# A change to a kernel

A Trainium2 kernel in raw Bass. Each change is traced through the code before it is run; then its result is given, and at the end why.

## The inputs

From the reference program:

~~~python
D_MODEL = 1024
BATCH = 1
SEQ = 256
DEPTH = 2
N_A_LAYERS = DEPTH // 2
N_B_LAYERS = DEPTH - N_A_LAYERS
POOL_WINDOWS = (2, 4, 8, 16)
N_POOL_GROUPS = len(POOL_WINDOWS)
POOL_GROUP = D_MODEL // N_POOL_GROUPS
HEAD_DIM = 64
N_HEADS = D_MODEL // HEAD_DIM
MOBA_BLOCK = 256
MOBA_TOPK = 3
Q_BLOCK = 128
NUM_BUCKETS = 32
MAX_DISTANCE = 128
D_FF = -(-8 * D_MODEL // (3 * 256)) * 256
EPS = 1e-6
DEPTH_2 = 1
F32 = jnp.float32
RMS_EPS = 1e-6
N_ATTN_HEADS = 8
ATTN_HEAD_DIM = 64
ATTN_W = N_ATTN_HEADS * ATTN_HEAD_DIM
IDX_HEADS = 16
IDX_DIM = 32
IDX_Q = IDX_HEADS * IDX_DIM
TOPK_MAX = 256
Q_BLOCK_2 = 64
N_BUCKETS = 32
RWKV_HEADS = 8
RWKV_HEAD = 64
RWKV_W = RWKV_HEADS * RWKV_HEAD
DECAY_LORA = 64
ICLR_LORA = 64
GATE_LORA = 128
RWKV_IN = 3 * RWKV_W + DECAY_LORA + ICLR_LORA + GATE_LORA
GN_EPS = 64e-5
RWKV_START = 3 * ATTN_W + IDX_Q + IDX_DIM + IDX_HEADS
N_IN = RWKV_START + RWKV_IN + 2 * D_MODEL
N_EXPERTS = 64
N_GROUPS = 8
TOPK_GROUPS = 4
MOE_TOPK = 8
def setup_inputs(seed=0):
    out = dict(first_inputs(seed))
    for name, value in second_inputs(seed + 1).items():
        if name != "x":
            out[name + "_2"] = value
    return out
def setup_inputs(seed=0):
    import zlib
    import numpy as np
    out = dict(_drawn_inputs(seed))
    spreads = {}
    factors = {'norm1_g_2': 2.681,
     'k_k_2': 47.576,
     'k_a_2': 4.667,
     'lnx_g_2': 30.829,
     'lnx_b_2': 23.595,
     'final_g_2': 7.565,
     'norm2_g_2': 4.289}
    for name, (base, spread) in spreads.items():
        noise = np.random.default_rng([zlib.crc32(name.encode()), seed]).standard_normal(out[name].shape)
        drawn = base * np.exp(spread * noise) if base else spread * noise
        out[name] = jnp.asarray(drawn.astype(out[name].dtype))
    for name, factor in factors.items():
        out[name] = (out[name] * factor).astype(out[name].dtype)
    return out
~~~

## The kernel

This version passes the check below. Parts that the changes do not touch are left out, as marked.

~~~python
import math
from contextlib import ExitStack
import numpy as np
import concourse.bass as bass
from concourse import mybir
F32 = mybir.dt.float32
BF16 = mybir.dt.bfloat16
F32R = mybir.dt.float32r
I32 = mybir.dt.int32
ALU = mybir.AluOpType
ACT = mybir.ActivationFunctionType
AX_X = mybir.AxisListType.X
P = 128
T = 256
TB = T // P
D = 1024
KC = D // P
D_FF = 2816
FFN_CHUNKS = D_FF // P
HEADS_1, HEADS_2, HEAD = 16, 8, 64
ATTN_W = HEADS_2 * HEAD
AC = ATTN_W // P
IDX_HEADS, IDX_DIM, TOP_KEYS = 16, 32, 64
# ... lines 24 to 26 left out
CH = 64
# ... lines 28 to 32 left out
SHIFTS = 32
MASKED = -1e30
TAKEN = -3e38
TILE = KC * P
SLOT = 3 * TILE
RING = 11
S_FFN1 = 0
S_KVQ = S_FFN1 + FFN_CHUNKS
S_ADA = S_KVQ + 8
S_O = S_ADA + 16
S_FFN2 = S_O + 3
# ... lines 44 to 51 stand in the diff
UNIT = KC * 2 * EXPERT_FF + 2 * D
GATE_UP = KC * 2 * EXPERT_FF
UNITS = 4
CAP = 64
PAIRS = EXPERTS // 2
QUADS = EXPERTS // 4
SHARED_GATE_UP = {0: {2: 0}, 1: {2: 1}}
# ... lines 59 to 115 left out
def build(nc, xT, vec, consts, selector, inv_count, pool_w, ws, rel, lora, router, router_bias, experts, out):
    bias_line = nc.dram_tensor("bias_line", (HEADS_1 + HEADS_2, SHIFTS, 2 * T), F32, kind="Internal").ap()
    dense_rows = nc.dram_tensor("dense_rows", (EXPERTS, T), F32, kind="Internal").ap()
    with ExitStack() as ctx:
        def sb(name, shape, dt=F32):
            return ctx.enter_context(nc.sbuf_tensor(name, shape, dt))
        def sem(name):
            return ctx.enter_context(nc.semaphore(name))
        ring_at = -(-nc.sbuf_base // 32) * 32
        ring = sb("ring", [P, RING * SLOT])
        scr_at = -(-nc.sbuf_base // 32) * 32
# ... lines 127 to 139 left out
        banks = ctx.enter_context(nc.psum_tensor("banks", [P, 8, 512], F32))
        B = [banks[:, i, :] for i in range(8)]
        def view(lo, *dims, base=scr):
            n = int(np.prod(dims))
            v = base[:, lo:lo + n]
            if len(dims) == 2:
                return v.rearrange("p (a b) -> p a b", a=dims[0])
            if len(dims) == 3:
                return v.rearrange("p (a b c) -> p a b c", a=dims[0], b=dims[1])
            return v
        def rounded(name, at, cols):
            return nc.alloc_sbuf_tensor_at(name, [P, cols], F32R, offset=at)[:]
        def slot(n):
            return ring[:, PLACE[n] * SLOT:(PLACE[n] + 1) * SLOT]
# ... lines 154 to 171 left out
        slot_lo = [rounded(f"slot_lo{q}", ring_at + 4 * SLOT * q, SLOT) for q in range(RING)]
        hq = sq
        ex, pts = view(2048, 3, 384), view(3200, 2, 384)
        nmax, rsum, rrec = small[:, 2:8], small[:, 8:14], small[:, 14:20]
        q1, k1, v1, bias1 = view(4352, KC, T), view(6400, KC, T), view(8448, TB, D), view(10496, HEADS_1, T)
        kv_hi = rounded("kv_hi", scr_at + 4 * 4352, KC * T).rearrange("p (c t) -> p c t", c=KC)
        kv_lo = rounded("kv_lo", scr_at, KC * T).rearrange("p (c t) -> p c t", c=KC)
        hq_hi = slot_lo[PLACE[S_KVQ + 1]][:, 0:KC * T].rearrange("p (c t) -> p c t", c=KC)
        hq_lo = h_lo
        v_hi = [rounded(f"v_hi{q}", scr_at + 4 * at, 2 * TILE) for q, at in enumerate((6400, 10496))]
        v_lo = [rounded(f"v_lo{g}", ring_at + 4 * (SLOT * PLACE[S_KVQ] + 2 * TILE * g), 2 * TILE) for g in range(KC // 2)]
        kq_hi = [slot_lo[PLACE[S_KVQ]][:, q * TILE:(q + 1) * TILE] for q in range(3)]
        csil, csig = small[:, 20:28], small[:, 28:36]
        modrow = view(12032, 3, 512)
        line_sb, sel_sb = view(13952, 2 * T), view(0, 2 * T)
# ... lines 187 to 198 stand in the diff
        b5, b3, b4, b1, b2, b6 = (spare(at, AC, T) for at in (3584, 6656, 7680, 12288, 13312, 14336))
        m_ab, m_lev = spare(4608, NCH * AC, CH), spare(5632, NCH * AC, CH)
        vt, bt, kt = (spare(8704 + 1024 * i, NCH * AC, CH) for i in range(3))
        loraw = spare(10752, 2 * ATTN_W)
        m_ak, m_rb, m_rk, inv = (view(2048 + 1024 * i, NCH * AC, CH) for i in range(4))
        f0, f1 = (view(2048 + 1024 * i, AC, T) for i in range(2))
        inv_t, xm = view(6432, NCH * AC, CH), view(7456, NCH * AC, CH)
        gst, rhs_u, u_sb = view(8480, 2, AC, CH), view(8992, AC, CH), view(9248, AC, CH)
        p_end = small[:, 40:56].rearrange("p (a b) -> p a b", a=AC)
        mixed, mixed_r = view(6432, KC, T), view(4096, KC, T)
        score_e, choice, grp8, gsum, gtop, gwork, cwork, sel_e, den = (
            view(6432, TB, EXPERTS), view(6560, TB, EXPERTS), view(6688, TB, GROUPS, 8), view(6816, TB, GROUPS), view(6832, TB, 8),
            view(6848, TB, GROUPS), view(6864, TB, EXPERTS), view(6992, TB, EXPERTS), view(7120, TB))
        mask_e, rank_e, dense_e = view(7122, TB, EXPERTS), view(7250, TB, EXPERTS), view(7378, TB, EXPERTS)
        routerw, rbias = view(10030, KC, EXPERTS), view(10542, EXPERTS)
        beyond, flag = small[:, 58:59], small[:, 59:60].bitcast(I32)
        def unit(u):
            lo = (7, 9, 0, 2)[u] * SLOT
# ... lines 217 to 232 left out
        weighted = view(9216, 2, T)
        landed = [sem(f"weights_landed{i}") for i in range(RING)]
        w_used = sem("weights_used")
        x_loaded, vec_loaded, const_loaded, sel_loaded, pool_loaded = (sem(s) for s in ("x_loaded", "vec_loaded", "const_loaded", "sel_loaded", "pool_loaded"))
        sq_ready, ss_ready, rt_ready, h_ready, x_ready = (sem(s) for s in ("sq_ready", "ss_ready", "rt_ready", "h_ready", "x_ready"))
        ones_ready, line_ready, line_copied, line_stored, bias_loaded = (sem(s) for s in ("ones_ready", "line_ready", "line_copied", "line_stored", "bias_loaded"))
        pool_d, pool_y = sem("pool_d"), sem("pool_y")
        gu_ready, sig_ready, act_ready = sem("gu_ready"), sem("sig_ready"), sem("act_ready")
        proj_ready, proj_used, res_ready = sem("proj_ready"), sem("proj_used"), sem("res_ready")
        s_ready, s_used, max_ready, exp_ready, p_ready, pt_ready, pts_ready, o_ready, o_copied = (
            sem(s) for s in ("s_ready", "s_used", "max_ready", "exp_ready", "p_ready", "pt_ready", "pts_ready", "o_ready", "o_copied"))
        csig_ready, csil_ready, mod_copied, mod_turned, mod_ready = (
            sem(s) for s in ("csig_ready", "csil_ready", "mod_copied", "mod_turned", "mod_ready"))
# ... lines 246 to 255 stand in the diff
            sem(n) for n in ("rhs_ready", "rhs_copied", "u_ready", "u_copied", "g_ready", "state_ready", "y_ready", "y_copied"))
        gn_sum, gn_sq, gn_var, gn_rt, rw_ready = (sem(n) for n in ("gn_sum", "gn_sq", "gn_var", "gn_rt", "rw_ready"))
        br_ready, mixed_ready = sem("br_ready"), sem("mixed_ready")
        logits_ready, scores_ready, gates_ready, gates_turned, gates_copied, gates_stored = (
            sem(n) for n in ("logits_ready", "scores_ready", "gates_ready", "gates_turned", "gates_copied", "gates_stored"))
        shared_landed, shared_gated, tok_turned, tok_hi_ready, tok_lo_ready = (sem(n) for n in ("shared_landed", "shared_gated", "tok_turned", "tok_hi_ready", "tok_lo_ready"))
        mask_ready, rank_ready, beyond_ready, beyond_sum, flag_ready = (sem(n) for n in ("mask_ready", "rank_ready", "beyond_ready", "beyond_sum", "flag_ready"))
        gu_landed, down_landed = [sem(f"gu_landed{u}") for u in range(UNITS)], [sem(f"down_landed{u}") for u in range(UNITS)]
        pick_turned, spread_ready = sem("pick_turned"), sem("spread_ready")
        pick_ready, gather_ready, gather_copied = sem("pick_ready"), sem("gather_ready"), sem("gather_copied")
        pair_gu, pair_sig, pair_act, pair_turned, pair_act_t, pair_down, pair_hi, pair_lo, pair_spread = (
            sem(n) for n in ("pair_gu", "pair_sig", "pair_act", "pair_turned", "pair_act_t", "pair_down", "pair_hi", "pair_lo", "pair_spread"))
# ... lines 268 to 274 stand in the diff
        LHALF = NCH * AC // 2
        def level_bank(b0, half, col):
            return banks[:, b0 + 2 * half:b0 + 2 * half + 2, col:col + LHALF // 2 * CH].rearrange("p a (j t) -> p a j t", t=CH)
        def level_half(a, half):
            return a[:, half * LHALF:(half + 1) * LHALF, :].rearrange("p (j a) t -> p a j t", a=2)
        def four_heads(b0):
            return banks[:, b0:b0 + 2, 0:2 * CH].rearrange("p a (b t) -> p a b t", t=CH)
        def by_bank(a):
# ... lines 283 to 295 stand in the diff
            sp.dma_start(relw[:], rel).then_inc(sel_loaded, 16)
            sp.dma_start(x[:], xT).then_inc(x_loaded, 16)
            sp.dma_start(vecs[:], vec).then_inc(vec_loaded, 16)
            sp.dma_start(icnt, inv_count).then_inc(pool_loaded, 16)
            sp.dma_start(poolw, pool_w).then_inc(pool_loaded, 16)
            def load(n):
                sp.dma_start(slot(n), ws[n]).then_inc(landed[PLACE[n]], 16)
            for n in range(RING):
                if n == 2:
                    sp.wait_ge(line_copied, 1)
                    heads = HEADS_1 + HEADS_2
                    sp.dma_start(bias_line, line_sb[0:heads, :].unsqueeze(1).broadcast_to([heads, SHIFTS, 2 * T])).then_inc(line_stored, 16)
                    sp.dma_start(con[:], consts).then_inc(const_loaded, 16)
                load(n)
            with sp.Fori(1, S_TURNS // RING) as i:
                for s in range(RING):
                    sp.wait_ge(w_used, RING * i + (s + 1 - RING))
                    sp.dma_start(slot(s), ws[RING * i + s]).then_inc(landed[s], 16)
# ... lines 314 to 319 stand in the diff
                sp.dma_start(unit(u)[:, GATE_UP:], experts[e, :, GATE_UP:]).then_inc(down_landed[u], 16)
            sp.wait_ge(inv_ready, 1)
            sp.dma_start(SHARED_UNIT, experts[0]).then_inc(shared_landed, 16)
            for u, (done, count) in enumerate(((y_ready, NCH), (br_ready, 3), (res_ready, 4 + 1), (res_ready, 4 + 4))):
                if u == 1:
                    sp.wait_ge(rw_ready, 1)
                sp.wait_ge(done, count)
                load_gate_up(u, 1 + u)
                load_down(u, 1 + u)
            with sp.Fori(1, QUADS) as i:
                for k in range(2):
                    sp.wait_ge(pair_gu, 2 * i + (k - 1))
                    for u in (2 * k, 2 * k + 1):
                        load_gate_up(u, 4 * i + (1 + u))
                    sp.wait_ge(pair_down, 4 * i + 2 * (k - 1))
                    for u in (2 * k, 2 * k + 1):
                        load_down(u, 4 * i + (1 + u))
            sp.wait_ge(flag_ready, 1)
            overflow = sp.value_load(flag[0:1, :])
            with sp.If(overflow > 0):
                sp.wait_ge(pair_spread, PAIRS)
                for u in range(UNITS):
                    sp.dma_start(unit(u), experts[1 + u]).then_inc(unit_landed[u], 16)
                with sp.Fori(1, EXPERTS // UNITS) as i:
                    for u in range(UNITS):
                        sp.wait_ge(unit_used, UNITS * i + (u + 1 - UNITS))
                        sp.dma_start(unit(u), experts[UNITS * i + (1 + u)]).then_inc(unit_landed[u], 16)
            for b in range(4):
                sp.wait_ge(out_ready, b + 1)
                sp.dma_start(out[:, 2 * b:2 * b + 2, :], x[:, 2 * b:2 * b + 2, :]).then_inc(out_done, 16)
# ... lines 350 to 366 stand in the diff
            pool.wait_ge(gates_copied, 1)
            pool.dma_start(dense_rows, dense_t[0:EXPERTS, :]).then_inc(gates_stored, 16)
            pool.wait_ge(gates_stored, 16)
            pool.wait_ge(flag_ready, 1)
            overflow = pool.value_load(flag[0:1, :])
            with pool.If(overflow > 0):
                pool.wait_ge(pair_spread, PAIRS)
                for u in range(UNITS):
                    pool.dma_start(wb[:, u, :], dense_rows[u:u + 1, :].partition_broadcast(P)).then_inc(wb_landed[u], 16)
                with pool.Fori(1, EXPERTS // UNITS) as i:
                    for u in range(UNITS):
                        pool.wait_ge(unit_used, UNITS * i + (u + 1 - UNITS))
                        pool.dma_start(wb[:, u, :], dense_rows[bass.ds(UNITS * i + u, 1), :].partition_broadcast(P)).then_inc(wb_landed[u], 16)
        @block.tensor
        def _(pe):
            def wait_slot(n):
                pe.wait_ge(landed[PLACE[n]], 16 * LOADS[n])
# ... lines 384 to 401 left out
            def three(out, hi, lo, move_hi, move_lo, start, stop):
                nc.tensor.matmul(out, hi, move_hi, start=start, stop=False, skip_group_check=True)
                nc.tensor.matmul(out, hi, move_lo, start=False, stop=False, skip_group_check=True)
                return nc.tensor.matmul(out, lo, move_hi, start=False, stop=stop, skip_group_check=True)
            def ffn(base, k, done):
                clear_y()
                with pe.Fori(0, 2) as i:
                    for s in range(RING + 1):
                        if s < RING:
                            w, lo, bank = gu_hi[s % 2], slot_lo[PLACE[base + s]], B[4 + s % 2]
                            pe.wait_ge(gu_lo_ready, RING * i + (done + s + 1))
                            for half in range(2):
                                for c in range(KC):
                                    part = slice(half * TILE + c * P, half * TILE + (c + 1) * P)
                                    if s == 0 and half == 0:
                                        pe.wait_ge(h_lo_ready, H_PARTS[k] + c + 1)
                                    mm = three(bank[:, half * T:(half + 1) * T], w[:, part], lo[:, part], h_hi[:, c, :], h_lo[:, c, :], c == 0, c == KC - 1)
                            mm.then_inc(gu_ready, 1)
                        if s >= 1:
                            a = (s - 1) % 2
                            w, lo = down_hi[a], slot_lo[PLACE[base + s - 1]][:, 2 * TILE:]
                            pe.wait_ge(act_ready, RING * i + (done + s))
                            pe.wait_ge(down_lo_ready, RING * i + (done + s))
                            for c in range(KC):
                                part = slice(c * P, (c + 1) * P)
                                mm = three(B[c // 2][:, c % 2 * T:c % 2 * T + T], w[:, part], lo[:, part], act_hi[a], act_lo[a], False, False)
# ... lines 428 to 442 stand in the diff
                        r, b = j % 2 * HEAD, B[j % 2]
                        if n0 + j >= 2:
                            pe.wait_ge(s_used, n0 + j - 1)
                        lo = slice(r, r + HEAD)
                        nc.tensor.matmul(b[:, 0:T], qT[lo, j // 2, P:T], kT[lo, j // 2, :], start=True, stop=True)
                        nc.tensor.matmul(b[:, T:T + P], qT[lo, j // 2, 0:P], kT[lo, j // 2, 0:P], start=True, stop=True).then_inc(s_ready, 1)
                    if 2 <= j <= heads + 1:
# ... lines 450 to 467 left out
            nc.tensor.matmul(B[7][0:HEADS_1 + HEADS_2, :], relw[:], sel_sb[0:BUCKETS + 1, :], start=True, stop=True).then_inc(line_ready, 1)
# ... lines 469 to 478 left out
            def modulation(n):
                wait_slot(S_ADA + n)
                w = slot(S_ADA + n)
                for b in range(6):
                    c, j = divmod(6 * n + b, 12)
                    r = 32 * (j % 4)
                    mm = nc.tensor.matmul(B[5 + j // 4][r:r + 1, :], csil[:, c:c + 1], w[:, b * 512:(b + 1) * 512], start=(c == 0), stop=(c == KC - 1),
                                          skip_group_check=True, tile_position=(0, r))
# ... lines 487 to 500 stand in the diff
                w_hi, w_lo = (w.rearrange("p (t c m) -> p t c m", t=2, c=KC) for w in (v_hi[g % 2], v_lo[g]))
                for tb in range(TB):
                    tokens = slice(tb * P, (tb + 1) * P)
                    proj_three(U_V1 + 2 * g + tb, lambda c: (kv_hi[:, c, tokens], kv_lo[:, c, tokens]), lambda c: (w_hi[:, :, c, :], w_lo[:, :, c, :]),
                               KV_PARTS if g == tb == 0 else None)
            for n in range(KQ_TILES):
                pe.wait_ge(kvq_w_lo, V_PAIRS + n + 1)
                i = KC + n
                w_hi, w_lo = kq_hi[n % 3], slot_lo[PLACE[S_KVQ + i // 3]][:, i % 3 * TILE:(i % 3 + 1) * TILE]
                in_hi, in_lo = (kv_hi, kv_lo) if n < KC else (hq_hi, hq_lo)
                proj_three(U_K1 + n, lambda c: (w_hi[:, c * P:(c + 1) * P], w_lo[:, c * P:(c + 1) * P]), lambda c: (in_hi[:, c, :], in_lo[:, c, :]),
                           HQ_PARTS if n == KC else None)
            pe.wait_ge(proj_ready, U_Z)
            pe.sem_inc(w_used, 8)
            pe.wait_ge(proj_used, U_Z)
            pe.wait_ge(csil_ready, 1)
            attention(HEADS_1, 0, q1, k1, v1, ex, pts, B[4:5], between=modulation)
            pe.wait_ge(o_copied, HEADS_1 // 2)
            for i in range(24, 32):
                dc = i - 24
                wait_slot(S_O + dc // 3)
                w = tile_w(S_O, dc)
# ... lines 523 to 527 left out
            pe.sem_inc(w_used, 3)
            pe.wait_ge(mod_copied, 4)
            for q in range(4):
                for j in range(3):
                    for t in range(4):
                        row = slice(32 * q, 32 * q + 1)
                        mm = nc.tensor.matmul(B[4 + q][:, 4 * j + t:4 * j + t + 1], modrow[row, j, t * P:(t + 1) * P], ones[row, 0:1], start=True, stop=True)
            mm.then_inc(mod_turned, 1)
            pe.wait_ge(mod_ready, 1)
            norm_sum(3)
            ffn(S_FFN2, 3, FFN_CHUNKS)
# ... lines 539 to 556 stand in the diff
                for c in range(AC):
                    mm = nc.tensor.matmul(B[b0 + c // 2][:, c % 2 * T:c % 2 * T + T], headones, src[:, c, :], start=True, stop=True)
                return mm
            def low_rank(b0, lo, src, col):
                for c in range(AC):
                    mm = nc.tensor.matmul(B[b0 + c // 2][:, c % 2 * T:c % 2 * T + T], loraw[lo, col + c * P:col + (c + 1) * P], lo_t[lo, src, :], start=True, stop=True)
                mm.then_inc(lora_out, 1)
# ... lines 564 to 573 left out
            for i in range(5, 48):
                if i in IDX_AT:
                    pe.wait_ge(proj_used, u_of(18))
                    indexer(IDX_AT.index(i))
                if i == LORA_AT:
                    pe.wait_ge(relu_ready, 4)
                    pe.wait_ge(lora_loaded, 16)
                    pe.wait_ge(lora_in, 2)
                    low_rank(0, slice(0, 64), 0, 0)
                    low_rank(2, slice(64, 128), 0, 0)
                if i == KK_AT:
                    pe.wait_ge(kk_sq, 1)
                    pe.wait_ge(decay_ready, 1)
                    head_sums(b2, 0).then_inc(kk_sum, 1)
                if i == BONUS_AT:
# ... lines 589 to 597 stand in the diff
                    pe.sem_inc(w_used, 1)
            pe.wait_ge(proj_ready, u)
            pe.sem_inc(w_used, 1)
            pe.wait_ge(proj_used, u)
            low_rank(6, slice(0, 128), 1, ATTN_W)
            pe.wait_ge(bonus_used, 1)
            attention(HEADS_2, HEADS_1, q2, k2, v2, ex2, pts2, B[4:6])
            pe.wait_ge(o_copied, (HEADS_1 + HEADS_2) // 2)
            def pairs(fn):
                for i in range(NCH * AC):
                    for p in range(2):
                        c, hp = divmod((i + p * NCH * AC // 2) % (NCH * AC), AC)
                        mm = fn(c, hp, slice(p * HEAD, (p + 1) * HEAD))
# ... lines 611 to 614 left out
            pe.wait_ge(tilde_ready, 1)
            for n, src in enumerate((v_t, b5, k_t)):
                pairs(lambda c, hp, rows: nc.tensor.matmul(block_of(2 * n, c, hp, rows), src[rows, hp, c * CH:(c + 1) * CH], ident[rows, rows], start=True, stop=True)).then_inc(turned, 1)
            pair_list = [(b5, b4, 6), (b4, b5, 0), (k_t, b4, 2), (b5, b3, 4), (k_t, b3, 6)]
            for n, (lhs, rhs, b0) in enumerate(pair_list):
                if n in (1, 2, 3):
                    pe.wait_ge(turned_used, n)
# ... lines 622 to 628 left out
            def half_level(half, b0, col, stationary, moving):
                for j in range(LHALF):
                    for p in range(2):
                        k, rows = j ^ p, slice(p * HEAD, (p + 1) * HEAD)
                        n = half * LHALF + k
                        lo = col + k // 2 * CH
# ... lines 635 to 647 left out
            def place(b0, hp, rows):
# ... lines 649 to 711 left out
            for b in range(4):
                for c in range(4):
                    lo = (b // 2) * P
# ... lines 715 to 760 left out
            def two_quads(i, n=None):
                first, last = n == 0, n == QUADS // 2 - 1
                shared_gu, shared_down = SHARED_GATE_UP.get(n, {}), SHARED_DOWN.get(n, {})
                for k in range(4):
# ... lines 765 to 794 left out
                    for half in range(2):
                        for f in range(2):
                            for j, u in enumerate(us):
                                lo = GATE_UP + f * D + half * 512
# ... lines 799 to 830 left out
        def _(act):
# ... lines 832 to 849 left out
            def ffn(base, k, done):
                def first_part(dst, s, lo, hi, signal):
                    nc.scalar.activation(dst, slot(base + s)[:, lo:hi], ACT.Copy).then_inc(signal, 1)
# ... lines 853 to 867 left out
            def evacuate(u, dst, n=T, func=ACT.Copy):
                act.wait_ge(proj_ready, u + 1)
                nc.scalar.activation(dst, PROJ_BANKS[u % 3][:, 0:n], func).then_inc(proj_used, 1)
# ... lines 871 to 898 left out
            def first_parts(dst, t0, nt):
# ... lines 900 to 902 left out
                lo = SLOT * PLACE[S_KVQ] + t0 * TILE
                nc.scalar.activation(dst, ring[:, lo:lo + nt * TILE], ACT.Copy).then_inc(kvq_w_hi, 1)
            first_parts(v_hi[0], 0, 2)
            norm_squares(2)
            for c in range(0, KC, 2):
                act.wait_ge(h_ready, H_BASE[2] + c + 2)
                nc.scalar.activation(kv_hi[:, c:c + 2, :], h[:, c:c + 2, :], ACT.Copy).then_inc(h_hi_ready, 1)
# ... lines 910 to 912 left out
            for g in range(V_PAIRS):
# ... lines 914 to 917 left out
                if g == V_PAIRS - 2:
                    keys_queries_parts(0)
                    keys_queries_parts(1)
                    act.wait_ge(h_ready, H_BASE[2] + 2 * KC)
                    for c in range(0, KC, 2):
                        nc.scalar.activation(hq_hi[:, c:c + 2, :], hq[:, c:c + 2, :], ACT.Copy).then_inc(h_hi_ready, 1)
            for n in range(KQ_TILES):
                if n + 2 < KQ_TILES:
                    keys_queries_parts(n + 2)
                evacuate(U_K1 + n, k1[:, n, :] if n < KC else q1[:, n - KC, :])
            attention(HEADS_1, 0, h, ex, pts, B[4:5])
            act.wait_ge(w_used, S_O)
            for q in range(4):
                nc.scalar.activation(modrow[32 * q:32 * q + 1, :, :], banks[32 * q:32 * q + 1, 5:8, :], ACT.Copy).then_inc(mod_copied, 1)
            ffn_start(S_FFN2)
            norm_squares(3)
# ... lines 934 to 947 stand in the diff
            dsts += [d[:, c, :] for d in (sig_a, sig_r) for c in range(KC)]
            def indexer(n):
                nk = (n // 2 + 1) * P
                act.wait_ge(idx_ready, n + 1)
                if n:
                    act.wait_ge(relu_used, n)
                for r in range(4):
                    src = B[r].rearrange("p (a t) -> p a t", a=2)[:, :, 0:nk]
# ... lines 956 to 961 stand in the diff
                    act.wait_ge(shifted, 2)
                    nc.scalar.activation(lo_t[0:64, 0, :], lo_t[0:64, 0, :], ACT.Tanh).then_inc(lora_in, 1)
                    nc.scalar.activation(lo_t[:, 1, :], lo_t[:, 1, :], ACT.Sigmoid).then_inc(lora_in, 1)
                if i == DECAY_AT:
                    act.wait_ge(lora_out, 1)
                    for c in range(AC):
                        nc.scalar.activation(b1[:, c, :], B[c // 2][:, c % 2 * T:c % 2 * T + T], ACT.Sigmoid, bias=vcol("decay_w0", c)).then_inc(act_step, 1)
                    act.wait_ge(lora_out, 2)
                    for c in range(AC):
                        mm = nc.scalar.activation(b5[:, c, :], B[2 + c // 2][:, c % 2 * T:c % 2 * T + T], ACT.Sigmoid, bias=vcol("iclr_a0", c))
                    mm.then_inc(iclr_ready, 1)
                    act.wait_ge(act_step, AC)
                    nc.scalar.activation(b1, b1, ACT.Exp, scale=-math.exp(-0.5)).then_inc(decay_ready, 1)
                if i == KK_SQRT_AT:
                    act.wait_ge(kk_sum, 1)
                    nc.scalar.activation(b6, banks[:, 0:2, :].rearrange("p a (b t) -> p (a b) t", b=2), ACT.Sqrt).then_inc(kk_norm, 1)
                evacuate(u, d, func=ACT.Copy if i < 32 else ACT.Sigmoid)
# ... lines 979 to 985 stand in the diff
            for n, dst in enumerate((vt, bt, kt)):
                act.wait_ge(turned, n + 1)
                nc.scalar.activation(dst, pair_bank(2 * n), ACT.Copy).then_inc(turned_used, 1)
            for n in range(len(LEVELS)):
                for half in range(2):
                    act.wait_ge(level_x, 2 * n + half + 1)
                    nc.scalar.activation(level_half(xm, half), level_bank(0, half, 0), ACT.Copy).then_inc(x_copied, 1)
            for c in range(NCH):
                act.wait_ge(rhs_ready, c + 1)
                nc.scalar.activation(by_bank(rhs_u), four_heads(0), ACT.Copy).then_inc(rhs_copied, 1)
# ... lines 996 to 998 left out
                nc.scalar.activation(by_bank(u_sb), four_heads(2), ACT.Copy).then_inc(u_copied, 1)
                act.wait_ge(y_ready, c + 1)
                nc.scalar.activation(by_bank(b1[:, :, c * CH:(c + 1) * CH]), four_heads(6), ACT.Copy).then_inc(y_copied, 1)
            act.wait_ge(gn_var, 1)
            nc.scalar.activation(f1, banks[:, 0:2, :].rearrange("p a (b t) -> p (a b) t", b=2), ACT.Sqrt, scale=1.0 / HEAD, bias=gn_eps).then_inc(gn_rt, 1)
            norm_squares(6)
            act.wait_ge(logits_ready, 1)
            nc.scalar.activation(score_e, B[0][:, 0:TB * EXPERTS].rearrange("p (a e) -> p a e", a=TB), ACT.Sigmoid).then_inc(scores_ready, 1)
            for b in range(4):
                act.wait_ge(tok_turned, b + 1)
                nc.scalar.activation(tok_hi[:, b // 2, b % 2 * 512:(b % 2 + 1) * 512], B[4 + b], ACT.Copy).then_inc(tok_hi_ready, 1)
            act.wait_ge(gates_turned, 1)
            nc.scalar.activation(dense_t[0:EXPERTS, :], B[5][0:EXPERTS, 0:T], ACT.Copy).then_inc(gates_copied, 1)
            def copy_gathered(q, step, bank):
                nc.scalar.activation(gathered_h[q % 2][:, 2 * step:2 * step + 2, :], bank.rearrange("p (c s) -> p c s", c=2), ACT.Copy).then_inc(gather_copied, 1)
# ... lines 1014 to 1016 left out
            def two_quads(i, n=None):
                first, last = n == 0, n == QUADS // 2 - 1
# ... lines 1019 to 1056 left out
        def _(dve):
# ... lines 1058 to 1067 left out
            def ffn(base, done, k, weight, meanwhile=None):
                def second_part(hi, s, lo, to, signal):
                    nc.vector.tensor_tensor(slot_lo[PLACE[base + s]][:, lo:to], slot(base + s)[:, lo:to], hi.bitcast(F32), ALU.subtract).then_inc(signal, 1)
# ... lines 1071 to 1155 left out
            for g in range(4):
                dve.wait_ge(pool_y, g + 1)
                for e in range(2):
                    c = 2 * g + e
                    last = nc.vector.scalar_tensor_tensor(x[:, c, :], B[g][:, e * T:(e + 1) * T], vcol("pool_scale", c), x[:, c, :], ALU.mult, ALU.add)
# ... lines 1161 to 1164 left out
            def second_part(n, dst, hi, at):
                dve.wait_ge(kvq_w_hi, n + 1)
                lo = SLOT * PLACE[S_KVQ] + at
                nc.vector.tensor_tensor(dst, ring[:, lo:lo + dst.shape[-1]], hi.bitcast(F32), ALU.subtract).then_inc(kvq_w_lo, 1)
# ... lines 1169 to 1196 left out
            dve.wait_ge(bias_loaded, 16 * P // SHIFTS)
# ... lines 1198 to 1206 left out
            for dst, col, g in ((scale1, 8, "norm1_g"), (scale2, 32, "norm2_g")):
                last = nc.vector.scalar_tensor_tensor(dst[:], mod[:, col:col + 8], 1.0, vecs[:, VEC[g][0]:VEC[g][1]], ALU.add, ALU.mult)
# ... lines 1209 to 1212 left out
            for c in range(KC):
                last = nc.vector.scalar_tensor_tensor(x[:, c, :], x[:, c, :], vcol("final_norm", c), rinv[:], ALU.mult, ALU.mult)
                if c % 2:
                    last.then_inc(x_ready, 1)
            def norm_modulated(k, scale, shift):
                dve.wait_ge(rt_ready, k + 1)
                then(nc.vector.reciprocal(rinv[:], rt[:]))
                for c in range(KC + 1):
                    if c < KC:
                        nc.vector.scalar_tensor_tensor(h[:, c, :], x[:, c, :], scale[:, c:c + 1], rinv[:], ALU.mult, ALU.mult).then_inc(dve_step, 1)
                    if c:
                        dve.wait_ge(dve_step, steps[0] + c)
# ... lines 1225 to 1238 stand in the diff
                    nc.vector.scalar_tensor_tensor(zs[:, c, :], zs[:, c, :], vcol("tshift_mu", c), zr[:, c, 1:], ALU.mult, ALU.add).then_inc(shifted, 1)
            for n in range(4):
                qb, cp = n // 2, n % 2
                nk = (qb + 1) * P
                dve.wait_ge(relu_ready, n + 1)
                for r in range(4):
                    for cc in range(2):
                        head = (2 * cp + cc) * 4 + r
                        acc, rl, w = work[:, parts[qb]], relu_i[:, 2 * r + cc, 0:nk], iw[:, qb, head:head + 1]
                        prev = causal[:, parts[qb]] if cp == 0 and r == 0 and cc == 0 else acc
                        then(nc.vector.scalar_tensor_tensor(acc, rl, w, prev, ALU.mult, ALU.add))
                dve.sem_inc(relu_used, 1)
# ... lines 1251 to 1262 left out
            dve.wait_ge(shifted, ZR)
# ... lines 1264 to 1310 left out
            nc.vector.tensor_tensor(inv, pair_bank(0), every("first"), ALU.mult).then_inc(pair_used, 1)
# ... lines 1312 to 1362 left out
            def gated_residual(first, sem_of, gate):
                for b in range(4):
                    dve.wait_ge(sem_of, first + b + 1) if first is not None else None
                    for c in (2 * b, 2 * b + 1):
                        last = nc.vector.scalar_tensor_tensor(x[:, c, :], B[b][:, c % 2 * T:c % 2 * T + T], mod[:, gate + c:gate + c + 1], x[:, c, :], ALU.mult, ALU.add)
# ... lines 1368 to 1413 left out
            def build_pick(buf, e):
                by_token = rank_e[:, :, e] if isinstance(e, slice) else rank_e[:, :, bass.ds(e, 4)]
                slots = cst("slots").unsqueeze(1).unsqueeze(1).broadcast_to([P, TB, 4, CAP])
                dst = pick[buf].rearrange("p a (e s) -> p a e s", e=4)
# ... lines 1418 to 1425 left out
            def two_quads(i, n=None):
                first, last = n == 0, n == QUADS // 2 - 1
# ... lines 1428 to 1473 left out
            for c in range(KC):
                last = nc.vector.scalar_tensor_tensor(x[:, c, :], x[:, c, :], vcol("final_g", c), rinv[:], ALU.mult, ALU.mult)
# ... lines 1476 to 1495 left out
def layout(i):
# ... lines 1497 to 1507 left out
    iq, ik, iw = w_in[:, o:o + 512], w_in[:, o + 512:o + 544], w_in[:, o + 544:o + 560]
# ... lines 1509 to 1516 left out
    lora = np.concatenate([np.concatenate([i["decay_up_2"][0], i["iclr_up_2"][0]], 0), i["gate_up_2"][0]], 1)
# ... lines 1518 to 1547 left out
~~~

## The check

Each version is built for the chip and then run in the instruction-level simulator with its race detector on. The run must end, and the outputs must be finite and agree with the reference within bounds. A version can fail by a data race, a semaphore race, a deadlock, NaN or inf, wrong values, a read of memory that it has not written, or a refusal by the build. The simulator fills memory that was never written with NaN and refuses most reads of bytes that still belong to an earlier tile.

## Change 1, to the kernel above

~~~diff
--- before.py
+++ after.py
@@ -44,8 +44,8 @@
 S_WIN = S_FFN2 + FFN_CHUNKS
 S_BR = S_WIN + 16
 N_SLOTS = S_BR + 6
-S_TURNS = S_WIN + RING
-PLACE = [n % RING for n in range(S_TURNS)] + [10, 0, 1, 2, 3] + [10, 0, 1, 4, 2, 3]
+S_TURNS = S_WIN + RING - 1
+PLACE = [n % RING for n in range(S_TURNS)] + [10, 0, 1, 2, 3, 10] + [10, 0, 1, 4, 2, 3]
 LOADS = [PLACE[:n + 1].count(PLACE[n]) for n in range(N_SLOTS)]
 TENANT = [max((m for m in range(n) if PLACE[m] == PLACE[n]), default=None) for n in range(N_SLOTS)]
 ZR_ORDER = (12, 13, *range(12))
@@ -187,12 +187,18 @@
         q2, k2, v2, iqT = view(2048, AC, T), view(3072, AC, T), view(4096, TB, ATTN_W), view(5120, AC, T)
         ikr, iw = view(6144, T), view(6400, TB, IDX_HEADS)
         zr = view(6432, ZR, T + 1)
-        sig_a, sig_r = view(10030, KC, T), view(12078, KC, T)
+        sig_a, sig_r = view(10032, KC, T), view(12080, KC, T)
         o2, rw = view(0, AC, T), view(1024, AC, T)
+        in_hi = slot_lo[4][:, 0:KC * T].rearrange("p (c t) -> p c t", c=KC)
+        in_lo = kv_lo
+        win_hi = [rounded(f"win_hi{q}", scr_at + 4 * (10032 + TILE * q), TILE) for q in range(4)]
+        win_hi3 = rounded("win_hi_three", scr_at + 4 * 10032, 3 * TILE)
+        win_hi2 = rounded("win_hi_two", scr_at + 4 * 2048, 2 * TILE)
+        win_late = [rounded(f"win_late{q}", ring_at + 4 * (5 * SLOT + 8704 + TILE * q), TILE) for q in range(2)] + [slot_lo[4][:, 2 * TILE:]]
         def spare(lo, *dims):
             return view(5 * SLOT + lo, *dims, base=ring)
         bias2, relu_i, mask2 = spare(4608, HEADS_2, T), spare(8704, 8, T), spare(11776, 384)
-        work, top8 = view(14126, 384), view(14510, 2, 8)
+        work, top8 = view(14128, 384), view(14512, 2, 8)
         ex2, pts2 = spare(8704, 3, 384), spare(9856, 2, 384)
         zs = spare(0, ZR, T)
         r_t, k_t, v_t, lo_t = zs[:, 0:4, :], zs[:, 4:8, :], zs[:, 8:12, :], zs[:, 12:14, :]
@@ -246,10 +252,10 @@
         out_ready, out_done = sem("out_ready"), sem("out_done")
         bias2_loaded, lora_loaded, router_loaded = sem("bias2_loaded"), sem("lora_loaded"), sem("router_loaded")
         idx_ready, relu_ready, relu_used = sem("idx_ready"), sem("relu_ready"), sem("relu_used")
-        shifted, lora_in, lora_out, decay_ready, iclr_ready, gate_ready = (
-            sem(n) for n in ("shifted", "lora_in", "lora_out", "decay_ready", "iclr_ready", "gate_ready"))
+        shifted, lora_in, lora_out, decay_ready, iclr_ready = (
+            sem(n) for n in ("shifted", "lora_in", "lora_out", "decay_ready", "iclr_ready"))
         kk_sq, kk_sum, kk_norm, bonus_in, bonus_sum, bonus_used = (sem(n) for n in ("kk_sq", "kk_sum", "kk_norm", "bonus_in", "bonus_sum", "bonus_used"))
-        v_ready, tilde_ready, turned, turned_used = (sem(n) for n in ("v_ready", "tilde_ready", "turned", "turned_used"))
+        tilde_ready, turned, turned_used = (sem(n) for n in ("tilde_ready", "turned", "turned_used"))
         pair_ready, pair_used, level_m, level_x, x_copied, level_d, inv_ready = (
             sem(n) for n in ("pair_ready", "pair_used", "level_m", "level_x", "x_copied", "level_d", "inv_ready"))
         rhs_ready, rhs_copied, u_ready, u_copied, g_ready, state_ready, y_ready, y_copied = (
@@ -268,7 +274,7 @@
         unit_landed, wb_landed = [sem(f"unit_landed{u}") for u in range(UNITS)], [sem(f"wb_landed{u}") for u in range(UNITS)]
         unit_used, dense_gu, dense_sig, dense_step, dense_act = (sem(n) for n in ("unit_used", "dense_gu", "dense_sig", "dense_step", "dense_act"))
         h_hi_ready, h_lo_ready = sem("h_hi_ready"), sem("h_lo_ready")
-        kvq_w_hi, kvq_w_lo = sem("kvq_weights_hi"), sem("kvq_weights_lo")
+        kvq_w_hi, kvq_w_lo, win_w_hi, win_w_lo = (sem(n) for n in ("kvq_weights_hi", "kvq_weights_lo", "win_weights_hi", "win_weights_lo"))
         gu_hi_ready, gu_lo_ready, down_hi_ready, down_lo_ready = (sem(n) for n in ("gu_hi_ready", "gu_lo_ready", "down_hi_ready", "down_lo_ready"))
         dve_step, act_step = sem("dve_step"), sem("act_step")
         block = ctx.enter_context(nc.Block())
@@ -283,13 +289,24 @@
             return a.rearrange("p (a b) t -> p a b t", a=2)
         H_BASE = [0, 8, 16, 32, 40, 40, 48, 56]
         H_PARTS = {1: 0, 3: 3 * KC}
-        KV_PARTS, HQ_PARTS = KC, 2 * KC
+        KV_PARTS, HQ_PARTS, IN_PARTS = KC, 2 * KC, 4 * KC
         PROJ_BANKS = [B[4], B[5], B[7]]
         U_V1, U_K1, U_Q1 = 0, 8, 16
         U_Z = 24
+        def win_group(i):
+            return 2 + i - 5
+        def win_hi_of(i):
+            return win_hi[i % 4] if i < 32 else win_late[i % 3]
+        def win_tile(i):
+            return PLACE[S_WIN + i // 3], slice(i % 3 * TILE, (i % 3 + 1) * TILE)
         IDX_AT, LO_AT, LORA_AT, DECAY_AT, KK_AT, KK_SQRT_AT, BONUS_AT = (18, 21, 24, 27), 30, 31, 33, 41, 42, 45
         V_PAIRS = KC // 2
         KQ_TILES = 2 * KC
+        def load_toeplitz(eng, dst, first, heads, signal):
+            for a in range(P // SHIFTS):
+                start = first * SHIFTS * 2 * T + P - 1 - SHIFTS * a
+                src = bass.AP(bias_line.tensor, start, [[2 * T - 1, SHIFTS], [SHIFTS * 2 * T, heads], [1, T]])
+                eng.dma_start(dst[SHIFTS * a:SHIFTS * (a + 1)], src).then_inc(signal, 16)
         @block.sync
         def _(sp):
             sp.dma_start(sel_sb[0:BUCKETS + 1, :], selector).then_inc(sel_loaded, 16)
@@ -314,6 +331,9 @@
             for n in range(S_TURNS // RING * RING, N_SLOTS):
                 sp.wait_ge(w_used, TENANT[n] + 1)
                 load(n)
+                if n == S_WIN + 10:
+                    load_toeplitz(sp, bias2, HEADS_1, HEADS_2, bias2_loaded)
+                    sp.dma_start(loraw, lora).then_inc(lora_loaded, 16)
             def load_gate_up(u, e):
                 sp.dma_start(unit(u)[:, 0:GATE_UP], experts[e, :, 0:GATE_UP]).then_inc(gu_landed[u], 16)
             def load_down(u, e):
@@ -350,17 +370,17 @@
             sp.wait_ge(out_done, 64)
         @block.gpsimd
         def _(pool):
-            def load_toeplitz(dst, first, heads, signal):
-                for a in range(P // SHIFTS):
-                    start = first * SHIFTS * 2 * T + P - 1 - SHIFTS * a
-                    src = bass.AP(bias_line.tensor, start, [[2 * T - 1, SHIFTS], [SHIFTS * 2 * T, heads], [1, T]])
-                    pool.dma_start(dst[SHIFTS * a:SHIFTS * (a + 1)], src).then_inc(signal, 16)
             pool.wait_ge(line_stored, 16)
             pool.wait_ge(proj_ready, U_K1)
-            load_toeplitz(bias1, 0, HEADS_1, bias_loaded)
-            pool.wait_ge(w_used, S_WIN + 5)
-            load_toeplitz(bias2, HEADS_1, HEADS_2, bias2_loaded)
-            pool.dma_start(loraw, lora).then_inc(lora_loaded, 16)
+            load_toeplitz(pool, bias1, 0, HEADS_1, bias_loaded)
+            def second_part(n, dst, src, hi):
+                pool.wait_ge(win_w_hi, n + 1)
+                nc.gpsimd.tensor_tensor(dst, src, hi.bitcast(F32), ALU.subtract).then_inc(win_w_lo, 1)
+            second_part(0, slot_lo[PLACE[S_WIN]], slot(S_WIN), win_hi3)
+            second_part(1, slot_lo[PLACE[S_WIN + 1]][:, 0:2 * TILE], slot(S_WIN + 1)[:, 0:2 * TILE], win_hi2)
+            for i in range(5, 48):
+                place, cols = win_tile(i)
+                second_part(win_group(i), slot_lo[place][:, cols], slot(S_WIN + i // 3)[:, cols], win_hi_of(i))
             pool.wait_ge(mixed_ready, 4)
             pool.dma_start(routerw, router).then_inc(router_loaded, 16)
             pool.dma_start(rbias, router_bias.partition_broadcast(P)).then_inc(router_loaded, 16)
@@ -428,15 +448,6 @@
                             mm.then_inc(w_used, 1)
             def tile_w(base, i):
                 return slot(base + i // 3)[:, i % 3 * TILE:(i % 3 + 1) * TILE]
-            def proj(u, n, lhs, rhs, chunks=KC, fresh=None):
-                bank = PROJ_BANKS[u % 3]
-                if u >= 3:
-                    pe.wait_ge(proj_used, u - 2)
-                for c in range(chunks):
-                    if fresh is not None:
-                        pe.wait_ge(h_ready, fresh + c + 1)
-                    mm = nc.tensor.matmul(bank[:, 0:n], lhs(c), rhs(c), start=(c == 0), stop=(c == chunks - 1))
-                return mm.then_inc(proj_ready, 1)
             def attention(heads, n0, qT, kT, v, ex, pts, o_banks, between=None):
                 for j in range(heads + 3):
                     if j < heads:
@@ -487,14 +498,14 @@
                 mm.then_inc(w_used, 1)
             pe.wait_ge(const_loaded, 16)
             norm_sum(2)
-            def proj_three(u, stationary, moving, ready=None):
+            def proj_three(u, stationary, moving, ready=None, n=T):
                 bank = PROJ_BANKS[u % 3]
                 if u >= 3:
                     pe.wait_ge(proj_used, u - 2)
                 for c in range(KC):
                     if ready is not None:
                         pe.wait_ge(h_lo_ready, ready + c + 1)
-                    mm = three(bank[:, 0:T], *stationary(c), *moving(c), c == 0, c == KC - 1)
+                    mm = three(bank[:, 0:n], *stationary(c), *moving(c), c == 0, c == KC - 1)
                 mm.then_inc(proj_ready, 1)
             for g in range(V_PAIRS):
                 pe.wait_ge(kvq_w_lo, g + 1)
@@ -539,18 +550,17 @@
             norm_sum(4)
             norm_sum(5)
             def u_of(i):
-                return U_Z + 1 + i
+                return U_Z + 4 + i - 5
             u = U_Z
-            for t0, w0, nt in ((0, 0, 3 * P), (3, 3, P), (4, 4, IDX_HEADS)):
-                wait_slot(S_WIN + t0 // 3)
-                w = tile_w(S_WIN, t0)
-                if t0 == 0:
-                    w3 = slot(S_WIN).rearrange("p (t c m) -> p t c m", t=3, c=KC)
+            for g, (nt, w_hi, w_lo) in enumerate(((3, win_hi3, slot_lo[PLACE[S_WIN]]), (2, win_hi2, slot_lo[PLACE[S_WIN + 1]][:, 0:2 * TILE]))):
+                pe.wait_ge(win_w_lo, g + 1)
+                w_hi, w_lo = (w.rearrange("p (t c m) -> p t c m", t=nt, c=KC) for w in (w_hi, w_lo))
                 for tb in range(TB):
-                    proj(u, nt, lambda c: h[:, c, tb * P:(tb + 1) * P], (lambda c: w3[:, :, c, :]) if t0 == 0 else (lambda c: w[:, c * P:c * P + nt]),
-                         fresh=H_BASE[5] if t0 == tb == 0 else None)
+                    tokens = slice(tb * P, (tb + 1) * P)
+                    proj_three(u, lambda c: (in_hi[:, c, tokens], in_lo[:, c, tokens]), lambda c: (w_hi[:, :, c, :], w_lo[:, :, c, :]),
+                               IN_PARTS if g == tb == 0 else None, nt * P)
                     u += 1
-                if t0 == 0:
+                if g == 0:
                     pe.wait_ge(proj_ready, u)
                     pe.sem_inc(w_used, 1)
             def head_sums(src, b0):
@@ -589,9 +599,10 @@
                     pe.wait_ge(iclr_ready, 1)
                     pe.wait_ge(bonus_in, 1)
                     head_sums(b2, 2).then_inc(bonus_sum, 1)
-                wait_slot(S_WIN + i // 3)
-                w = tile_w(S_WIN, i)
-                proj(u, T, lambda c: w[:, c * P:(c + 1) * P], lambda c: h[:, c, :])
+                pe.wait_ge(win_w_lo, win_group(i) + 1)
+                place_i, cols = win_tile(i)
+                w_hi, w_lo = win_hi_of(i), slot_lo[place_i][:, cols]
+                proj_three(u, lambda c: (w_hi[:, c * P:(c + 1) * P], w_lo[:, c * P:(c + 1) * P]), lambda c: (in_hi[:, c, :], in_lo[:, c, :]))
                 u += 1
                 if i % 3 == 0:
                     pe.wait_ge(proj_ready, u - 1)
@@ -934,14 +945,28 @@
             act.wait_ge(mod_turned, 1)
             ffn(S_FFN2, 3, FFN_CHUNKS)
             norm_squares(4)
+            def first_part(dst, n, lo, hi):
+                act.wait_ge(landed[PLACE[n]], 16 * LOADS[n])
+                nc.scalar.activation(dst, slot(n)[:, lo:hi], ACT.Copy).then_inc(win_w_hi, 1)
+            def tile_part(i):
+                first_part(win_hi_of(i), S_WIN + i // 3, i % 3 * TILE, (i % 3 + 1) * TILE)
+            first_part(win_hi3, S_WIN, 0, 3 * TILE)
             norm_squares(5)
+            for c in range(0, KC, 2):
+                act.wait_ge(h_ready, H_BASE[5] + c + 2)
+                nc.scalar.activation(in_hi[:, c:c + 2, :], h[:, c:c + 2, :], ACT.Copy).then_inc(h_hi_ready, 1)
+            first_part(win_hi2, S_WIN + 1, 0, 2 * TILE)
             u = U_Z
-            for t0, nt in ((0, 3 * P), (3, P)):
-                for tb in range(TB):
-                    evacuate(u, v2[:, tb, t0 * P:t0 * P + nt], nt)
-                    u += 1
             for tb in range(TB):
-                evacuate(u, iw[:, tb, :], IDX_HEADS)
+                evacuate(u, v2[:, tb, 0:3 * P], 3 * P)
+                u += 1
+            tile_part(5)
+            tile_part(6)
+            for tb in range(TB):
+                act.wait_ge(proj_ready, u + 1)
+                bank = PROJ_BANKS[u % 3]
+                nc.scalar.activation(v2[:, tb, 3 * P:], bank[:, 0:P], ACT.Copy)
+                nc.scalar.activation(iw[:, tb, :], bank[:, P:P + IDX_HEADS], ACT.Copy).then_inc(proj_used, 1)
                 u += 1
             dsts = [q2[:, c, :] for c in range(AC)] + [k2[:, c, :] for c in range(AC)] + [iqT[:, c, :] for c in range(AC)] + [ikr]
             dsts += [zr[:, c, 1:] for c in ZR_ORDER]
@@ -956,6 +981,10 @@
                     mm = nc.scalar.activation(relu_i[:, 2 * r:2 * r + 2, 0:nk], src, ACT.Relu)
                 mm.then_inc(relu_ready, 1)
             for i, d in enumerate(dsts, 5):
+                if i + 2 < 48:
+                    if i + 2 == 33:
+                        act.wait_ge(relu_used, 4)
+                    tile_part(i + 2)
                 if i in IDX_AT:
                     indexer(IDX_AT.index(i))
                 if i == LO_AT:
@@ -979,7 +1008,7 @@
                 u += 1
             act.wait_ge(lora_out, 3)
             act.wait_ge(tilde_ready, 1)
-            nc.scalar.activation(b6, banks[:, 6:8, :].rearrange("p a (b t) -> p (a b) t", b=2), ACT.Copy).then_inc(gate_ready, 1)
+            nc.scalar.activation(b6, banks[:, 6:8, :].rearrange("p a (b t) -> p (a b) t", b=2), ACT.Copy)
             attention(HEADS_2, HEADS_1, o2, ex2, pts2, B[4:6])
             def pair_bank(b0):
                 return banks[:, b0:b0 + 2, :].rearrange("p a (b t) -> p (a b) t", t=CH)
@@ -1225,14 +1254,17 @@
                         nc.vector.tensor_scalar(h[:, c - 1, :], h[:, c - 1, :], mod[:, shift + c - 1:shift + c], None, ALU.add).then_inc(h_ready, 1)
                 steps[0] += KC
             norm_modulated(5, scale1, 0)
-            dve.wait_ge(proj_used, U_Z + 6)
+            for c in range(0, KC, 2):
+                dve.wait_ge(h_hi_ready, (IN_PARTS + c) // 2 + 1)
+                nc.vector.tensor_tensor(in_lo[:, c:c + 2, :], h[:, c:c + 2, :], in_hi[:, c:c + 2, :].bitcast(F32), ALU.subtract).then_inc(h_lo_ready, 2)
+            dve.wait_ge(proj_used, U_Z + 4)
             then(nc.vector.tensor_scalar(iw, iw, IDX_HEADS ** -0.5 * IDX_DIM ** -0.5, None, ALU.mult))
             causal = cst("causal")
             parts = {1: slice(0, T), 0: slice(T, T + P)}
             dve.wait_ge(bias2_loaded, 16 * P // SHIFTS)
             then(nc.vector.memset(zr[:, :, 0:1], 0.0))
             def token_shift(lo, hi):
-                first = U_Z + 1 + 18
+                first = U_Z + 4 + 18 - 5
                 dve.wait_ge(proj_used, first + (ZR_ORDER.index(hi - 1) + 1))
                 then(nc.vector.tensor_tensor(zs[:, lo:hi, :], zr[:, lo:hi, 0:T], zr[:, lo:hi, 1:], ALU.subtract))
                 for c in range(lo, hi):
~~~

### Trace

1. Hunks in order.
- `S_TURNS` falls from 82 to 81 and `PLACE` is rebuilt: ring slots 4 and 10.
- Views: `sig_a`, `sig_r`, `work` and `top8` move up by 2; `in_hi`, `in_lo`, `win_hi*` and `win_late` are new.
- Semaphores `gate_ready` and `v_ready` go; `win_w_hi` and `win_w_lo` come.
- Helpers `win_group`, `win_hi_of`, `win_tile`; `load_toeplitz` now takes an engine.
- SP loads `bias2` and `loraw` after n = S_WIN+10.
- Pool computes the second parts in place in the ring.
- PE drops `proj`; `proj_three` takes `n`; two groups replace three, and tiles 5..47 use three products.
- ACT makes first parts, evacuates v2 and iw, drops the `gate_ready` increment.
- DVE makes `in_lo`; counts move to `U_Z + 4`.

2. Ring arithmetic. S_WIN = 71, S_BR = 87, N_SLOTS = 93. `PLACE` has 81+6+6 = 93 entries. Places of 71..80 are 5,6,7,8,9,10,0,1,2,3; 81..86 are 10,0,1,2,3,10; 87..92 are 10,0,1,4,2,3. `S_TURNS // RING` stays 7, so the Fori loads through 76 and the tail starts at 77. Tail waits are 67,68,69,70, then 77,78,79,80,81,82, then 87 for n=87. Load 90 goes to slot 4 with tenant 70, a weak wait of 71 alone. Could it overwrite `in_hi`? SP has already passed the wait of 87 in program order, and w_used reaches 87 only after `pe.wait_ge(proj_ready, u)` following tile 47. Slot 4 is safe.

3. w_used: 71 after FFN2, 72 after group 0, 73 at i=6, 74 at 9, 77 at 18, 78 at 21, 82 at 33, 86 at 45, 87 at the end. Tiles 45..47 (n=86) need 82, given at i=33; ACT wants them at iteration 43. Tiles 30..32 (n=81) need 77, given at i=18; ACT wants them at 28. Tiles 33..35 (n=82) need 78, given at 21, wanted at 31. No cycle.

4. The bias2 load is later than before (77 rather than 76). DVE sits at `dve.wait_ge(bias2_loaded, 64)`. Does PE at i=18 need DVE? Visible PE waits are `proj_used, u_of(18)` = 41, `win_w_lo` 16, the bank wait and `proj_ready` 41; ACT, Pool and PE itself supply them. ACT's indexer 0 skips `relu_used`. After 77 the load goes out, then DVE serves indexer 1 at i=21. The PE indexer body is left out. Four DMAs of 16 meet the 64; lora gives its 16.

5. Does SP read `bias_line` in order? SP itself never waits for `line_stored`. Pool does, then issues bias1, DVE waits `bias_loaded`, attention 1 depends on that, and PE's later w_used reaches SP. The chain closes it. Destinations: bias2 occupies ring columns 19968..22016, in slots 6 and 7 (tenants 72, 73); loraw at 26112..27136 is in slot 8 (tenant 74). w_used ≥ 77 frees all three.

6. Scratch extents. zr ends at 6432+14*257 = 10030. win_hi covers 10032..14128, work 14128..14512, top8 ..14528. bias1 already reaches 10496+4096 = 14592, so 14528 fits. 10032*4 = 40128 is a multiple of 32; so are 8192 and 4*24064.

7. win_hi reuse. win_hi3 (10032..13104) is written after `norm_squares(4)`, so FFN2 has finished; mod_turned has closed modrow. tile_part(5) writes win_hi[1], inside win_hi3, only after both group-0 evacuations: proj_ready ≥ 26. At iteration i, ACT writes tile i+2 into buffer (i+2)%4, last used by i-2; evacuation of i-1 proves PE past it. Pool's read came before PE's. Middle: i=18 writes tile 20 to win_hi[0], last tile 16. At 29 tile 31 goes to win_hi[3], last tile 27.
sig_a begins at evacuation of 32: 10032..10288 is win_hi[0], last tile 28. sig_a ends at 12080, sig_r at 14128; win_hi[3]'s last tile is 31. All earlier in PE order.

8. win_late. Tile 32 uses slot 4 columns 2048..3072, beside in_hi's 0..2048. Tiles 33 and 34 use spare 8704..10752, exactly relu_i. Is DVE still reading relu_i? `if i + 2 == 33: act.wait_ge(relu_used, 4)` closes it, and DVE needs relu_ready 4, given at i=27, so ACT does not block itself. Tile 35 at iteration 33 reuses tile 32's place, evacuated at iteration 32. Tile 47 reuses tile 44's, evacuated at 44 before iteration 45. ex2 and pts2 lie there too, but attention 2 follows `proj_used, u`.

9. win_hi2 at 2048..4096 overlies q2 and k2. q2 is first written by evacuation of tile 5, after both group-1 products. v2 begins at 4096, clear of it.

10. Input parts. h_lo_ready has had 8 for each of FFN1, kv, hq and FFN2, so IN_PARTS = 32. DVE adds 2 per pair; PE waits 33..40 and gets 34,36,38,40. DVE waits h_hi_ready 17..20 with one increment per pair. ACT waits h_ready 42..48, H_BASE[5] being 40, and norm 5 supplies eight. in_lo at 0..2048 is rewritten by attention 2's o2 only after projections. rw also lies there; its writers are in left-out lines, so an early bonus write to it cannot be excluded.

11. Weight parts. ACT increments win_w_hi in the order group 0, group 1, 5, 6, ... 47; `win_group(5)` = 2, last 44. Pool and PE use the same indices. ACT waits `landed` before each; Pool gets that through win_w_hi. Pool's in-place subtract touches SBUF only, with F32R output as the matmul needs. Pool reads `slot` after ACT's read finished. PE then never reads raw slot data.

12. Counts and shapes. Group 0 writes 384 columns, group 1 256; both fit a bank. Group 1 carries tile 3 and tile 4, and ACT takes 0:128 for v2 and 128:144 for iw; columns past 144 are never read. The v2 copy lacks an increment, but the next ACT copy carries it and the Trainium skill calls the ACT queue strict FIFO. Units: 24..27, then tile 5 at 28; `u_of(18)` = 41, token_shift first = 41, DVE's iw wait 28. All agree. `place_i` avoids shadowing PE's later `place`.

13. Removed names. `gate_ready`, `v_ready` and `proj` have no remaining use in the printed lines; left-out lines cannot be judged. b6 is read after attention 2, whose semaphores come from later ACT instructions.

14. Weighing: no printed line fails. The riskiest new access is tile 33's first part landing on relu_i, closed by the `relu_used, 4` wait; next is load 90 on in_hi, closed by SP's earlier wait of 87. Residual risk lies in unseen writers of scratch 0..2048 and uses of removed names. The forecast is a pass.

Verdict before the run: it passes the check (chance of passing: 80 in 100).

### Result

The version failed with a data race.

~~~text
RaceCondition: Single-core race (core 0)
READ(slot_lo1_60) without proper synchronization with prior op WRITE(ring) that updates weights_landed1 to 128, but this READ only waited on weights_landed1 >= 112. The prior op is SDMA packets on HWDGE queue of SP (qSPDynamicHW) engines 0,1,2,3,4,5,6,7,8,9,10,11,12,13,14,15 (#86 on engine 0).
Prior Instruction I-238 :  SP DMACopy wait:S[weights_used]>=68 out=[dt.float32@ring_set+3072:[[33792, 128], [1, 3072]]] in=[dt.float32@ws_set+30670848:[[3072, 128], [1, 3072]]] queue=qSPDynamicHW mode=Copy oob_is_err=True cce_op=AluOpType.bypass single_packet=False ant_dge_precooked=True  update:S[weights_landed1]+=16
Current Instruction I-3459 :  PE Matmult wait:S[h_lo_ready]>=33 out=[dt.float32@banks_set+2048:[[4096, 128], [1, 384]]] in=[dt.float32r@win_hi_three_82_set:[[3072, 128], [1024, 3], [1, 128]], dt.float32r@slot_lo1_60_set:[[3072, 128], [1, 128]]] start_tensor_calc=True stop_tensor_calc=False tile_size=(128, 128) tile_position=(0, 0) 
~~~

## Trying a fix

The PE matmul has `win_hi_three` as one operand and `slot_lo1` as the other; after `h_lo_ready>=33` it reads bytes that SP's ring load raising `weights_landed1` to 128 overwrote. Its activations should come from `slot_lo[4]`. The PE body already assigns `in_hi, in_lo = (kv_hi, kv_lo) if n < KC else (hq_hi, hq_lo)`, so both names are local to it and keep the last pair. S_KVQ + 1 is 23 and `PLACE[23]` is 1, so `in_hi` is `slot_lo[1]`, and `in_lo` is `hq_lo`. The new outer definitions `in_hi = slot_lo[4]` and `in_lo = kv_lo` set this off: every window projection on PE misses them. A repair has to make PE see the outer views. Renaming the local pair does so for all 47 projections; an added wait would leave the wrong operand.

~~~diff
--- before.py
+++ after.py
@@ -519,6 +519,6 @@
                 i = KC + n
                 w_hi, w_lo = kq_hi[n % 3], slot_lo[PLACE[S_KVQ + i // 3]][:, i % 3 * TILE:(i % 3 + 1) * TILE]
-                in_hi, in_lo = (kv_hi, kv_lo) if n < KC else (hq_hi, hq_lo)
-                proj_three(U_K1 + n, lambda c: (w_hi[:, c * P:(c + 1) * P], w_lo[:, c * P:(c + 1) * P]), lambda c: (in_hi[:, c, :], in_lo[:, c, :]),
+                kq_in_hi, kq_in_lo = (kv_hi, kv_lo) if n < KC else (hq_hi, hq_lo)
+                proj_three(U_K1 + n, lambda c: (w_hi[:, c * P:(c + 1) * P], w_lo[:, c * P:(c + 1) * P]), lambda c: (kq_in_hi[:, c, :], kq_in_lo[:, c, :]),
                            HQ_PARTS if n == KC else None)
             pe.wait_ge(proj_ready, U_Z)
~~~

The key and query loop keeps its operands, and the window projections now read `slot_lo[4]` and `kv_lo`, which ACT and DVE fill before `h_lo_ready` passes 32. No count or space changes. The first matmul of the first group failed, so everything after it is untested: a write of `rw` at columns 1024 to 2048 during tiles 45 to 47 would meet `in_lo`, and its writers are left out. A pass is more likely than not. Chance of passing: 72 in 100.

The patched version passed the check.

The run confirms that giving the PE loop's pair its own names cures the fault; no wait is added and no overlap given up. It ran in the simulator, not on a chip. It does not test the loop edit's two lines apart. Two phrases need correcting: "overwrote" should be "was not ordered against", and "fill before `h_lo_ready` passes 32" holds only for the first two of eight parts, since DVE adds 2 per pair.

## Why change 1 failed

An assignment anywhere in a Python function makes the name local to all of it, and the lambdas handed to `proj_three` look the name up there. Before the change only the key/query loop used this pair on PE. The window projections went through `proj`, which read `h` behind `h_ready`, so the leftover binding was harmless.

By the code a chip would be harmed too: PE would multiply FFN2 leftovers or window weights instead of the normalised input, and waiting for the load would not make that right.

The trace in hindsight. Step 10 failed. It matched the counts of `h_hi_ready` and `h_lo_ready` and assumed that PE's `in_hi` and `in_lo` were the tensors that ACT and DVE fill. The counts are right, but in the failing version they guard buffers that PE does not read. Step 1 called `in_hi` and `in_lo` new without searching for the names. The diff's context omits the assignment, but the printed kernel shows it in the same function, before the window projections.

Step 2's clearance of slot 4 from load 90 holds, yet the buffer PE really read lay in another slot. Step 11 ended with "PE then never reads raw slot data", which is false here, since load 78 may be writing raw weights where PE reads its input. Step 12 checked that `place_i` avoids shadowing `place` and stopped there, with the same question open for `in_hi`. Step 14 said that no printed line fails, which is false: the window projections on PE read `in_hi` and `in_lo` as the printed assignment left them. It ranked the `relu_used` and slot 4 accesses first, although neither is the fault. The ring and `w_used` arithmetic of steps 2 and 3 holds.

To carry over. When a change adds an outer buffer name that nested engine functions read, search each function for any assignment to that name. In Python one such assignment makes it local to the whole function, and a matching semaphore count can then guard a buffer that is not the one read.
